# A change to a kernel

A Trainium2 kernel in Tile for eight cores. Each change is traced through the code before it is run; then its result is given, and at the end why.

## The inputs

From the reference program:

~~~python
D_MODEL = 1024
BATCH = 1
SEQ = 256
DEPTH = 2
NORM_EPS = 1e-6
CONV_WIDTH = 4
DN_HEADS = 4
DN_HEAD_DIM = 128
DN_WIDTH = DN_HEADS * DN_HEAD_DIM
DN_CHUNK = 64
MB_HEADS = 4
MB_HEAD_DIM = 128
MB_WIDTH = MB_HEADS * MB_HEAD_DIM
MB_BLOCK = 256
MB_TOP_K = 3
MB_QUERY_BLOCK = 16
MB_SCALE = MB_HEAD_DIM ** -0.5
ROPE_THETA = 500000.0
ROPE_DIMS = MB_HEAD_DIM // 4
LRU_WIDTH = 512
LRU_GROUPS = 8
LRU_GROUP_DIM = LRU_WIDTH // LRU_GROUPS
LRU_C = 8.0
N_BRANCH = 3
FFN_HIDDEN = -(-8 * D_MODEL // (3 * 256)) * 256
IN_SPLIT_WIDTHS = (DN_WIDTH, DN_WIDTH, DN_WIDTH, DN_WIDTH, DN_HEADS, DN_HEADS,
                   MB_WIDTH, MB_WIDTH, MB_WIDTH, LRU_WIDTH, LRU_WIDTH, N_BRANCH * D_MODEL)
IN_COLS = sum(IN_SPLIT_WIDTHS)
kernel_name = 'hybrid_deltanet_moba_rglru_block'
~~~

The reference program's inputs, by name, type and shape, before any split over the cores:

~~~text
x: bfloat16 [1, 256, 1024]
norm_mix: bfloat16 [2, 1024]
w_in: bfloat16 [2, 1024, 7688]
b_gate: bfloat16 [2, 3072]
dn_conv: bfloat16 [2, 4, 1536]
dn_a_log: bfloat16 [2, 4]
dn_dt_bias: bfloat16 [2, 4]
dn_norm: bfloat16 [2, 128]
dn_out: bfloat16 [2, 512, 1024]
mb_out: bfloat16 [2, 512, 1024]
lru_conv_w: bfloat16 [2, 4, 512]
lru_conv_b: bfloat16 [2, 512]
lru_w_r: bfloat16 [2, 8, 64, 64]
lru_b_r: bfloat16 [2, 512]
lru_w_i: bfloat16 [2, 8, 64, 64]
lru_b_i: bfloat16 [2, 512]
lru_lambda: bfloat16 [2, 512]
lru_out: bfloat16 [2, 512, 1024]
w_o: bfloat16 [2, 1024, 1024]
norm_ffn: bfloat16 [2, 1024]
ffn_in: bfloat16 [2, 1024, 5632]
ffn_down: bfloat16 [2, 2816, 1024]
norm_final: bfloat16 [1024]
~~~

## The kernel

This version passes the check below. Parts that the changes do not touch are left out, as marked.

~~~python
import math
import numpy as np
import ml_dtypes
import concourse.bass as bass
from concourse import mybir
BF = mybir.dt.bfloat16
F32 = mybir.dt.float32
I32 = mybir.dt.int32
A = mybir.AluOpType
F = mybir.ActivationFunctionType
AX = mybir.AxisListType
GROUP = [list(range(8))]
ALL = ("core_a", "core_b", "hbm")
T = 256
PRI = 400
TS = 260
HX = 130
EPS = 1e-6
LN_EXP = "natural_log_exp_and_others"
def input_shard_spec():
    return {
        "dn_a_log": (None, ("core_a", "core_b")),
# ... lines 23 to 40 left out
    later = p[None, :] > p[:, None]
# ... lines 42 to 61 left out
def kernel(tc, ins, outs):
# ... lines 63 to 70 left out
    NOSYNC = mybir.DependencyInfo(mybir.DependencyClass.NoSync, mybir.DependencyReason.DATA)
    with tc.sbuf_pool(name="w", bufs=1) as wp, tc.sbuf_pool(name="s", bufs=1) as sp, \
            tc.psum_pool(name="pp", bufs=1) as pp:
        def ps_pj():
            return pp.tile([128, 512], F32, name="pj", tag="pj", bufs=4)
        def ps_dn():
            return pp.tile([128, 512], F32, name="dn", tag="dn", bufs=4)
        last_mm = {}
        def after(i, j, why):
            tc.add_manual_dep(i.ins, j.ins.name, NOSYNC, reason=why)
        def mm(key, o, lhsT, rhs, start, stop, chain=False):
            i = nc.tensor.matmul(o, lhsT, rhs, start=start, stop=stop)
            prev = last_mm.get(id(key))
            if prev is not None and (start or chain):
                after(i, prev[1], "bank order")
            last_mm[id(key)] = (key, i)
            return i
        def group(key, o, pairs):
            n = len(pairs)
            for i, (l, r) in enumerate(pairs):
                mm(key, o, l, r, i == 0, i == n - 1)
        act = nc.scalar.activation
        ts = nc.vector.tensor_scalar
        stt = nc.vector.scalar_tensor_tensor
        tt = nc.vector.tensor_tensor
        def halves(a):
            return a.rearrange("p (h t) -> p h t", h=2)
        def warm(n, behind=None):
            p = ps_dn()
            for _ in range(n):
                i = mm(p, p[:], ones[:], junkw[:], True, True)
                if behind is not None:
                    after(i, behind, "idle")
        tanhs = []
        in_set = [None]
        def ln_exp_set(behind=None):
            if in_set[0] is None or tanhs:
                i = nc.scalar.preload_act_table_set(LN_EXP)
                for j in tanhs + ([behind] if behind is not None else []):
                    after(i, j, "table set")
                tanhs.clear()
                in_set[0] = i
            return in_set[0]
        def tanh_set(*behind):
            i = nc.scalar.preload_act_table_set("exp_and_others")
            for j in behind:
                after(i, j, "table set")
            tanhs.append(i)
            return i
        def act_after(pre, *a, **k):
            i = act(*a, **k)
            after(i, pre, "table set")
            return i
        def tanh(*a, **k):
            i = act(a[0], a[1], F.Tanh, **k)
            tanhs.append(i)
            return i
        x = ins["x"]
        pre = ln_exp_set()
        ones = wp.tile([128, 128], BF, name="ones")
        nc.vector.memset(ones[:], 1.0)
        junkw = wp.tile([128, 512], BF, name="junkw")
        nc.vector.memset(junkw[:], 1.0)
        warm(14)
        xt = sp.tile([128, 2, 1024], BF, name="xt", tag="xg")
        xsrc = x[0].rearrange("(h p) d -> p h d", p=128)
        cb = wp.tile([128, 1056], BF, name="cb")
        rowA = wp.tile([64, 128], BF, name="rowA")
        rowN = wp.tile([8, 128], BF, name="rowN")
        rowB = wp.tile([32, 128], BF, name="rowB")
        adt = wp.tile([1, 4], BF, name="adt")
# ... lines 142 to 152 left out
        ident = cb[:, 0:128]
# ... lines 154 to 158 left out
        cr = wp.tile([32, 512], F32, name="cr")
# ... lines 160 to 162 left out
        phase = [0]
        def load(o, i):
            if phase[0] == 0:
                dq.dma_start(out=o, in_=i)
            else:
                held[phase[0]].append((o, i))
        def release(n, behind):
            for o, i in held[n]:
                d = dq.dma_start(out=o, in_=i)
                tc.add_manual_dep(d.ins, behind.ins.name, mybir.DependencyInfo(
                    mybir.DependencyClass.Sync, mybir.DependencyReason.DATA), reason="loads behind an exchange")
        W = []
        K0, Q0, V0, LY0, LX0, Z0, MV0, MQ0, MK0, G0 = 0, 128, 256, 384, 448, 512, 576, 640, 768, 896
        for l in range(2):
            w = {}
            win = wp.tile([128, 8, 1280], BF, name=f"win{l}")
            wab = wp.tile([128, 8, 8], BF, name=f"wab{l}")
            src = ins["w_in"][l].rearrange("(k p) c -> p k c", p=128)
            def ld(c0, n, off):
                load(win[:, :, c0:c0 + n], src[:, :, bass.ds(off, n)])
            phase[0] = l
# ... lines 184 to 199 left out
            wri = wp.tile([128, 2, 64], BF, name=f"wri{l}")
            load(wri[64:128, 0, :], ins["lru_w_r"][l, 0])
            load(wri[64:128, 1, :], ins["lru_w_i"][l, 0])
            if l == 0:
# ... lines 204 to 207 left out
                load(rowB[25:27, 0:64], ins["dn_norm"][:, :])
# ... lines 209 to 220 left out
            if l == 0:
                xown = wp.tile([128, 2, 128], BF, name="xown")
                load(xown[:], x[0, :, bass.ds(pid * 128, 128)].rearrange("(h p) d -> p h d", p=128))
            phase[0] = 2 * l
            wout = wp.tile([128, 2, 8, 128], BF, name=f"wout{l}")
            load(wout[0:64, 1, :, :], ins["mb_out"][l].rearrange("(s p) d -> p s d", p=64))
            load(wout[64:128, 1, :, :], ins["lru_out"][l].rearrange("(s p) d -> p s d", p=64))
            load(wout[0:64, 0, :, :], ins["dn_out"][l].rearrange("(s p) d -> p s d", p=64))
            wo = wp.tile([128, 8, 128], BF, name=f"wo{l}")
            load(wo[:], ins["w_o"][l].rearrange("(k p) d -> p k d", p=128))
            wfi = wp.tile([128, 8, 704], BF, name=f"wfi{l}")
# ... lines 232 to 234 left out
            wfd = wp.tile([128, 3, 1024], BF, name=f"wfd{l}")
# ... lines 236 to 240 left out
        nf = wp.tile([128, 256], BF, name="nf")
        nfs = ins["norm_final"].rearrange("(f c) -> f c", f=4)
        load(nf[:], nfs.unsqueeze(0).to_broadcast([32, 4, 256]))
        epsc = wp.tile([128, 1], F32, name="epsc")
        nc.vector.memset(epsc[:], EPS)
        cf = wp.tile([128, 512], F32, name="cf")
        tri2 = cf[:, 0:256]
        onesf = cf[:, 128:256]
        strict = cf[:, 256:384]
        identf = cf[:, 384:512]
# ... lines 251 to 254 left out
        grpB = wp.tile([128, 128], F32, name="grpB")
        nc.gpsimd.tensor_copy(grpB[:], cb[:, 928:1056])
        lnh = wp.tile([128, 1], F32, name="lnh")
        nc.vector.memset(lnh[:], math.log(0.5))
        tiny = wp.tile([128, 1], F32, name="tiny")
        nc.vector.memset(tiny[:], 1.0e-30)
        powc = wp.tile([128, 4], F32, name="powc")
        nc.gpsimd.memset(powc[:, 0:2], 0.5)
        nc.gpsimd.memset(powc[:, 2:4], -0.5)
        cs = sp.tile([128, 3, TS], BF, name="cs", bufs=1)
        nc.gpsimd.memset(cs[:, :, 0:4], 0.0)
        lxs = sp.tile([128, TS], BF, name="lxs", bufs=1)
        nc.gpsimd.memset(lxs[:, 0:4], 0.0)
        xs = sp.tile([128, 2, 1024], BF, name="xs", tag="xn", bufs=1)
        st0 = wp.tile([128, 8], F32, name="st0")
        act_after(pre, xs[:, 0, :], xt[:, 0, :], F.Square, accum_out=st0[:, 0:1])
        stt(out=xs[:, 1, 0:512], in0=xt[:, 1, 0:512], scalar=1.0, in1=xt[:, 1, 0:512], op0=A.mult, op1=A.mult, accum_out=st0[:, 1:2])
# ... lines 272 to 279 left out
        colN = wp.tile([128, 8], F32, name="colN")
        colN_i = nc.vector.tensor_copy(colN[:], pca[:, 0:8])
        after(colN_i, xs_i, "tokens first")
        xw = sp.tile([128, 2, 8, HX], BF, name="xw")
# ... lines 284 to 293 left out
        colA = wp.tile([128, 64], F32, name="colA")
# ... lines 295 to 297 left out
        dtv = wp.tile([128, 2, 2], F32, name="dtv")
        nc.vector.memset(dtv[:], 0.0)
        nc.vector.tensor_copy(dtv[:, :, 0], pad[:, 2:4])
        nea = wp.tile([128, 2], F32, name="nea")
        act_after(pre, nea[:], pad[:, 0:2], F.Exp)
        ts(out=nea[:], in0=nea[:], scalar1=-1.0, scalar2=None, op0=A.mult)
        dc = wp.tile([128, 16], F32, name="dc")
        tl = wp.tile([128, 4], F32, name="tl")
# ... lines 306 to 308 left out
        ts(out=tl[:, 2:4], in0=colA[:, 32:34], scalar1=-1.0, scalar2=0.0, op0=A.mult, op1=A.max)
        tt(out=tl[:, 0:2], in0=tl[:, 0:2], in1=tl[:, 2:4], op=A.add)
        ts(out=dc[:, 4:6], in0=tl[:, 0:2], scalar1=4.0, scalar2=None, op0=A.mult)
        ts(out=dc[:, 6:8], in0=tl[:, 0:2], scalar1=-4.0, scalar2=None, op0=A.mult)
        for l in range(2):
            w = W[l]
            diag = wp.tile([128, 12, 128], BF, name=f"diag{l}")
# ... lines 316 to 322 left out
            wab2 = wp.tile([128, 8, 2], BF, name=f"wab2{l}")
            w.update(wab2=wab2)
        def wab_pick(l):
            srcab = W[l]["wab"][:].rearrange("p k (a h) -> p k a h", a=2)[:, :, :, bass.ds(head, 1)]
            i = nc.vector.tensor_copy(W[l]["wab2"][:, :, 0:1], srcab[:, :, 0, :])
            if l == 0:
                after(i, colN_i, "tokens first")
            ts(out=W[l]["wab2"][:, :, 1:2], in0=srcab[:, :, 1, :], scalar1=-1.0, scalar2=None, op0=A.mult)
        wab_pick(0)
        colB = wp.tile([128, 32], F32, name="colB")
        def setup_late():
# ... lines 334 to 339 left out
            for l in range(2):
                ldiag = wp.tile([128, 4, 64], BF, name=f"ldiag{l}")
# ... lines 342 to 345 left out
        xres = sp.tile([128, T], F32, name="xres")
        sel = wp.tile([128, 1024], BF, name="sel")
        def exchange(dst, src):
            with tc.collective(replica_groups=GROUP, shared_outs=[dst[:, 0], dst[:, 1]], sems=2) as cc:
                incs = [cc.remote_dma_broadcast_einops(dst[:, h], src[h], remote_sem=cc.sems[h], repeat="R p f -> S p R f") for h in range(2)]
                for h in range(2):
                    cc.wait_inc(cc.sems[h], incs[h], acquire=[dst[:, h]])
        xsend = []
        for i in range(3):
            t = wp.tile([128, 2, HX], BF, name=f"xsend{i}")
            nc.gpsimd.memset(t[:, :, 128:HX], 0.0)
            xsend.append(t)
        def send_half(h, xr, colw, xb):
            xsq = sp.tile([128, 128], BF, name="xsq", bufs=2)
            c = slice(h * 128, h * 128 + 128)
            act(xsq[:], xr[:, c], F.Square)
            pst = ps_dn()
            mm(pst, pst[:, 0:1], xsq[:], ones[:, 0:1], True, True)
            ts(out=xb[:, h, 0:128], in0=xr[:, c], scalar1=colw, scalar2=None, op0=A.mult)
            nc.vector.tensor_copy(xb[:, h, 128:129], pst[:, 0:1])
        red = [None]
        rb_mm = [None, None]
        def rstd_tiles():
            return sp.tile([128, 6], F32, name="rc", bufs=2), sp.tile([128, T], F32, name="rb")
        def rstd_half(h, xg, rc, rb):
            red[0] = nc.vector.tensor_reduce(out=rc[:, h:h + 1], in_=xg[:, h, :, 128], axis=AX.X, op=A.add)
            p = ln_exp_set()
            act_after(p, rc[:, 4 + h:5 + h], rc[:, h:h + 1], F.Ln, scale=1.0 / 1024, bias=epsc[:])
            act(rc[:, 2 + h:3 + h], rc[:, 4 + h:5 + h], F.Exp, scale=-0.5)
            dg = sp.tile([128, 128], F32, name="dg", bufs=2)
            ps = ps_dn()
            ts(out=dg[:], in0=identf, scalar1=rc[:, 2 + h:3 + h], scalar2=None, op0=A.mult)
            mm(ps, ps[:, 0:128], onesf, dg[:], True, True)
            rb_mm[1] = nc.vector.tensor_copy(rb[:, h * 128:h * 128 + 128], ps[:, 0:128])
        for l in range(2):
          with tc.manual_schedule(engines={nc.tensor.engine}):
# ... lines 382 to 387 left out
            def ab(b, k):
                mm(pab, pab[:, 2 * b:2 * b + 2], xw[:, b, k, 0:128], wab2[:, k, :], k == 0, k == 7)
# ... lines 390 to 396 left out
            else:
# ... lines 398 to 401 left out
                rc, rb = rstd_tiles()
                with tc.high_priority(offset=PRI):
                    for b in range(2):
                        rstd_half(b, xw, rc, rb)
                rcol = rc[:, 2:4]
                release(2, red[0])
            def evac_rb(o, p):
                if rb is None:
                    return act(o, p, F.Copy)
                return tt(out=o, in0=p, in1=rb[:], op=A.mult)
            evac_i = [None]
            def evac(b, ps, n, name):
                t = sp.tile([128, 384], BF, name=f"{name}{b}", tag=f"sv{b}", bufs=4)
                if b == 0:
                    nc.vector.tensor_copy(t[:, 0:n], ps[:, 0:n])
                else:
                    evac_i[0] = act(t[:, 0:n], ps[:, 0:n], F.Copy)
                return t
            def proj(p, o, c0, src, ks):
                for k in ks:
                    if len(src.shape) == 4:
                        mm(p, halves(o), win[:, k, c0:c0 + 128], src[:, :, k, 0:128], k == 0, k == 7)
                    else:
                        mm(p, o, win[:, k, c0:c0 + 128], src[:, k, :], k == 0, k == 7)
            H = slice(64, 128)
            L = slice(0, 64)
            ALLK = range(8)
            tk = sp.tile([128, 3, T], F32, name="tk", bufs=1)
            kq = sp.tile([128, 2, T], BF, name="kq", bufs=1)
            sqkq = sp.tile([128, 2, T], BF, name="sqkq", bufs=1)
            snd2 = sp.tile([128, T], BF, name="snd2", bufs=1)
            pv = ps_pj()
            proj(pv, pv[:, 0:T], V0, xw, ALLK)
            with tc.high_priority(offset=PRI):
                yab = sp.tile([128, 2, 2], F32, name="yab", bufs=1)
# ... lines 437 to 443 left out
                lab = sp.tile([128, 2, 2], F32, name="lab", bufs=1)
# ... lines 445 to 450 left out
                spl = sp.tile([128, 2, 2], F32, name="spl", bufs=1)
# ... lines 452 to 454 left out
                beta = sp.tile([128, 2], F32, name="beta", bufs=1)
                t_set = tanh_set(last_ln)
                act(beta[:], spl[:, :, 1], F.Exp, scale=-1.0)
                gcol = sp.tile([128, 2], F32, name="gcol", bufs=1)
# ... lines 459 to 461 left out
                gm = sp.tile([128, 3, 128], F32, name="gm", bufs=1)
# ... lines 463 to 481 left out
                ee = sp.tile([128, 384], F32, name="ee", bufs=1)
                after(act(ee[:], pe[:, 0:384], F.Exp), sq0, "keys first")
                ssk = sp.tile([128, 6], F32, name="ssk", bufs=1)
# ... lines 485 to 487 left out
                e16 = sp.tile([128, 2, 128], F32, name="e16", bufs=1)
                eof = sp.tile([128, 2, 128], F32, name="eof", bufs=1)
# ... lines 490 to 492 left out
                nud = sp.tile([128, 2, 128], BF, name="nud", bufs=1)
                nuo = sp.tile([128, 2, 128], BF, name="nuo", bufs=1)
                nld = sp.tile([128, 2, 128], BF, name="nld", bufs=1)
                nao = sp.tile([128, 2, 128], BF, name="nao", bufs=1)
                for b in range(2):
                    nud_i = stt(out=nud[:, b, :], in0=pks[b][:, 0:128], scalar=ssk[:, 4 + b:5 + b], in1=e16[:, b, :], op0=A.mult, op1=A.mult)
            if l:
                xn = sp.tile([128, 8, T], BF, name="xn", tag="xn", bufs=1)
# ... lines 501 to 510 left out
            vs = sp.tile([128, T], BF, name="vs", bufs=1)
            stt(out=vs[:], in0=tk[:, 2, :], scalar=1.0, in1=pv[:, T:2 * T], op0=A.add, op1=A.mult)
            evac_rb(lxs[:, 4:TS], plx[:, 0:T])
            with tc.high_priority(offset=PRI):
                nrm = sp.tile([128, 2], F32, name="nrm", bufs=1)
# ... lines 516 to 526 left out
                dpos = sp.tile([128, 2], F32, name="dpos", bufs=1)
# ... lines 528 to 569 left out
            qk = sp.tile([128, 2, T], BF, name="qk", bufs=1)
            act(qk[:].rearrange("p a t -> p (a t)"), pmq[:], F.Copy)
            group(plx, plx[H, T:2 * T], [(w["ldiag"][H, j, :], lxs[H, 1 + j:1 + j + T]) for j in range(4)])
            xc = sp.tile([128, T], BF, name="xc", bufs=1)
            act(xc[H, :], plx[H, T:2 * T], F.Identity, bias=colB[H, 17 + l:18 + l])
            gy = sp.tile([128, 2, T], F32, name="gy", bufs=1)
# ... lines 576 to 587 left out
            vb = sp.tile([128, 2, 128], BF, name="vb", bufs=1)
# ... lines 589 to 594 left out
            r2 = sp.tile([32, 2, T], F32, name="r2", bufs=1)
            nc.gpsimd.tensor_tensor(out=r2[:], in0=qk[0:32], in1=cosT.unsqueeze(1).to_broadcast([32, 2, T]), op=A.mult)
            r1 = sp.tile([32, 2, T], F32, name="r1", bufs=1)
# ... lines 598 to 614 left out
            tr = sp.tile([128, 2, T], F32, name="tr", bufs=1)
            tanh(tr[H, 0, :], pri[H, 0:T], scale=0.5, bias=dc[H, l:l + 1])
            tanh(tr[H, 1, :], pri[H, T:2 * T], scale=0.5, bias=dc[H, 2 + l:3 + l])
            la = sp.tile([128, 4, T], F32, name="la", bufs=1)
# ... lines 619 to 622 left out
            ui = sp.tile([128, T], F32, name="ui", bufs=1)
# ... lines 624 to 637 left out
            sm = sp.tile([128, 384], F32, name="sm", bufs=1)
            mx = sp.tile([128, 6], F32, name="mx", bufs=1)
            sc = 128 ** -0.5
            pn = sp.tile([128, 384], BF, name="pn", bufs=1)
# ... lines 642 to 663 left out
            zm = sp.tile([128, 2, 128], BF, name="zm", bufs=1)
            def zproj(b, ks):
                for k in ks:
                    mm(pzm, pzm[:, b * 128:(b + 1) * 128], xn[:, k, b * 128:(b + 1) * 128] if l else xn[:, b, k, 0:128], win[:, k, Z0:Z0 + 128], k == 0, k == 7)
# ... lines 668 to 670 left out
            tz = sp.tile([128, 2, 64], F32, name="tz", bufs=1)
            tanh(tz[:], zm[:, :, 0:64], scale=0.5)
            zg = sp.tile([128, 2, 64], F32, name="zg", bufs=1)
            stt(out=zg[:], in0=tz[:], scalar=1.0, in1=zm[:, :, 0:64], op0=A.add, op1=A.mult)
            m0 = sp.tile([128, 512], BF, name="m0", bufs=1)
            m1 = sp.tile([128, 256], BF, name="m1", bufs=1)
# ... lines 677 to 693 left out
            hs = sp.tile([128, T], F32, name="hs", bufs=1)
            nc.vector.tensor_tensor_scan(hs[H, :], la[H, 0, :], ui[H, :], 0.0, op0=A.mult, op1=A.add)
            stt(out=snd2[H, :], in0=gy[H, 0, :], scalar=0.5, in1=hs[H, :], op0=A.mult, op1=A.mult)
            tg = sp.tile([128, 3, T], BF, name="tg", bufs=1)
            pgs = {}
            def gate(b, ks=ALLK):
                if b not in pgs:
                    pgs[b] = ps_pj()
                proj(pgs[b], pgs[b][:, 0:T], G0 + 128 * b, xn, ks)
            with tc.high_priority(offset=PRI):
# ... lines 704 to 706 left out
                rv = sp.tile([128, 128], BF, name="rv", bufs=1)
                tt(out=rv[:], in0=vb[:, 1, :], in1=ps[:, 0:128], op=A.subtract)
            gate(1, range(4))
            with tc.high_priority(offset=PRI):
                ps2 = ps_dn()
                group(ps2, ps2[:, 0:128], [(t22, m1[:, 128:256])])
                mt = sp.tile([128, 128], BF, name="mt", bufs=1)
# ... lines 714 to 723 left out
            eq = sp.tile([128, 2], F32, name="eq", bufs=1)
            ts(out=eq[:], in0=psq[:, 0:2], scalar1=16.0 * 128 * EPS * 0.25, scalar2=16.0 * 128 * EPS * EPS, op0=A.mult, op1=A.add)
            ppt = ps_pj()[:].bitcast(BF)
            for i in range(3):
                nc.tensor.transpose(ppt[:, i * 128:(i + 1) * 128], pn[:, i * 128:(i + 1) * 128], ident)
            pT = sp.tile([128, 384], BF, name="pT", bufs=1)
# ... lines 730 to 734 left out
            with tc.high_priority(offset=PRI):
                ssq = sp.tile([128, 6], F32, name="ssq", bufs=1)
                jk = sp.tile([128, 2, 128], BF, name="jk", bufs=1)
                for b in range(2):
                    act(jk[:, b, :], po[:, b * 128:(b + 1) * 128], F.Square, accum_out=ssq[:, b:b + 1])
                stt(out=ssq[:, 2:4], in0=ssq[:, 0:2], scalar=1.0 / 128, in1=eq[:], op0=A.mult, op1=A.add)
                act_after(root_set, ssq[:, 2:4], ssq[:, 2:4], F.Ln)
                head_i = act(ssq[:, 4:6], ssq[:, 2:4], F.Exp, scale=-0.5)
                og = sp.tile([128, 2, 64], BF, name="og", bufs=1)
                for b in range(2):
                    stt(out=og[:, b, :], in0=po[:, b * 128:b * 128 + 64], scalar=ssq[:, 4 + b:5 + b], in1=zg[:, b, :], op0=A.mult, op1=A.mult)
            gate(2)
            with tc.high_priority(offset=PRI):
                pso = ps_dn()[:].bitcast(BF)
                for b in range(2):
                    nc.tensor.transpose(pso[0:64, b * 128:(b + 1) * 128], og[:, b, :], ident)
                snd = sp.tile([64, T], BF, name="snd", bufs=1)
                ts(out=snd[:], in0=pso[0:64, 0:T], scalar1=dc[0:64, 14 + l:15 + l], scalar2=None, op0=A.mult)
            if l == 0:
# ... lines 754 to 756 left out
                nc.vector.tensor_copy(xres[:], px[:, 0:256])
            gate(0)
            for b in (1, 2, 0):
                after(tanh(tg[:, b, :], pgs[b][:, 0:T], scale=0.5, bias=dc[:, 8 + 3 * l + b:9 + 3 * l + b]), head_i, "table set")
            ml = sp.tile([128, 8, T], BF, name="ml", tag="ml", bufs=1)
            dn8 = sp.tile([64, 8, T], BF, name="dn8", bufs=1)
            with tc.collective(replica_groups=GROUP, shared_outs=[ml[:], dn8[:]], sems=2) as cc:
                ra, rd = cc.sems
                inca = cc.remote_dma_broadcast_einops(ml[:], snd2[:], remote_sem=ra, repeat="R p f -> S p R f")
                incd = cc.remote_dma_broadcast_einops(dn8[:], snd[:], remote_sem=rd, repeat="R p f -> S p R f")
                cc.wait_inc(ra, inca, acquire=[ml[:]])
                cc.wait_inc(rd, incd, acquire=[dn8[:]])
            wout = w["wout"]
            mix = sp.tile([128, T], BF, name="mix", bufs=1)
            tmpm = sp.tile([128, T], BF, name="tmpm", bufs=2)
            pym = ps_pj()
            group(pym, pym[:, 0:T], [(wout[0:64, 1, s, :], ml[0:64, s, :]) for s in range(8)])
            stt(out=mix[:], in0=tg[:, 1, :], scalar=1.0, in1=pym[:, 0:T], op0=A.add, op1=A.mult)
            pyl = ps_pj()
            group(pyl, pyl[:, 0:T], [(wout[64:128, 1, s, :], ml[64:128, s, :]) for s in range(8)])
            stt(out=tmpm[:], in0=tg[:, 2, :], scalar=1.0, in1=pyl[:, 0:T], op0=A.add, op1=A.mult)
            tt(out=mix[:], in0=mix[:], in1=tmpm[:], op=A.add)
            tmpm = sp.tile([128, T], BF, name="tmpm", bufs=2)
            mixb = sp.tile([128, T], BF, name="mixb", bufs=1)
            mg = sp.tile([128, 2, 8, 128], BF, name="mg", tag="mg", bufs=1)
            pyds = [ps_pj(), ps_pj()]
            for h in range(2):
                c = slice(h * 128, h * 128 + 128)
                group(pyds[h], pyds[h][:, 0:128], [(wout[0:64, 0, s, :], dn8[:, s, c]) for s in range(8)])
            for h in range(2):
                c = slice(h * 128, h * 128 + 128)
                stt(out=tmpm[:, c], in0=tg[:, 0, c], scalar=1.0, in1=pyds[h][:, 0:128], op0=A.add, op1=A.mult)
                mixi = tt(out=mixb[:, c], in0=mix[:, c], in1=tmpm[:, c], op=A.add)
            warm(10)
            if l == 0:
                after(nc.vector.memset(sel[:], 0.0), mixi, "later")
                ts(out=sel[:, bass.ds(pid * 128, 128)], in0=ident, scalar1=2.0, scalar2=None, op0=A.mult)
                for i in range(12):
                    c0 = 8 + 8 * (i // 4) + 4 + i % 4
                    after(ts(out=W[1]["diag"][:, i, :], in0=ident, scalar1=colA[:, c0:c0 + 1], scalar2=None, op0=A.mult), mixi, "later")
                for i in range(4):
                    after(ts(out=W[1]["ldiag"][64:128, i, :], in0=cb[64:128, 64:128], scalar1=colB[64:128, 13 + i:14 + i], scalar2=None, op0=A.mult), mixi, "later")
# ... lines 799 to 801 left out
            xm = sp.tile([128, T], F32, name="xm")
            for h in range(2):
                group(pwos[h], pwos[h][:, 0:128], [(w["wo"][:, k, :], mg[:, h, k, :]) for k in range(8)])
            for h in range(2):
                c = slice(h * 128, h * 128 + 128)
                stt(out=xm[:, c], in0=pwos[h][:, 0:128], scalar=0.5, in1=xres[:, c], op0=A.mult, op1=A.add)
                send_half(h, xm, colB[:, l:l + 1], xsend[l])
            pds = [ps_pj() for _ in range(4)]
            def toks(a, i):
                return a[:, i // 2 * 128:i // 2 * 128 + 128]
            def split(a):
                return a.rearrange("p (S h a) -> p h S a", h=2, a=16)
            def merged(a):
                return a.rearrange("p (h S a) -> p h S a", h=2, a=16)
            if l:
                xhi = sp.tile([128, T], BF, name="xhi", bufs=1)
                nc.gpsimd.tensor_copy(merged(xhi[:]), split(xm[:]))
                xlo = sp.tile([128, T], BF, name="xlo", bufs=1)
                nc.gpsimd.tensor_tensor(out=merged(xlo[:]), in0=split(xm[:]), in1=merged(xhi[:]), op=A.subtract)
                for i in range(4):
                    mm(pds[i], pds[i][:], toks(xhi[:], i), sel[:, i % 2 * 512:i % 2 * 512 + 512], True, False)
                for i in range(4):
                    mm(pds[i], pds[i][:], toks(xlo[:], i), sel[:, i % 2 * 512:i % 2 * 512 + 512], False, False)
            warm(1 if l else 9)
            xg = sp.tile([128, 2, 8, HX], BF, name="xg", tag="xg")
            exchange(xg, [xsend[l][:, 0], xsend[l][:, 1]])
            pfs = []
            ms = (128, 128, 96)
            def ffn_in(j, i, ks):
                m = ms[j]
                if ks[0] == 0:
                    pfs.append(ps_dn())
                p = pfs[2 * j + i]
                for k in ks:
                    mm(p, halves(p[0:m, 0:T]), w["wfi"][:, k, i * 352 + j * 128:i * 352 + j * 128 + m], xg[:, :, k, 0:128], k == 0, k == 7)
            pfs.append(ps_dn())
            for h in range(2):
                group(pfs[0], pfs[0][:, h * 128:h * 128 + 128], [(w["wfi"][:, k, 0:128], xg[:, h, k, 0:128]) for k in range(8)])
            rc, rf = rstd_tiles()
            with tc.high_priority(offset=PRI):
                rstd_half(0, xg, rc, rf)
            ffn_in(0, 1, range(2))
            with tc.high_priority(offset=PRI):
                rstd_half(1, xg, rc, rf)
            if l == 0:
                release(1, red[0])
            ffn_in(0, 1, range(2, 8))
            at = sp.tile([128, 3, T], BF, name="at", bufs=1)
            wfd = w["wfd"]
            part = sp.tile([128, 8 * T], BF, name="part", tag="xn", bufs=1)
# ... lines 852 to 854 left out
            for j, m in enumerate(ms):
                yy = sp.tile([128, 2, T], F32, name="yy", bufs=2)
                tf = sp.tile([128, T], F32, name="tf", bufs=2)
# ... lines 858 to 867 left out
                else:
                    stt(out=at[0:m, j, :], in0=tf[0:m], scalar=1.0, in1=yy[0:m, 1, :], op0=A.add, op1=A.mult)
            def down(j, i):
                m = ms[j]
                if l:
                    mm(pds[i], pds[i][:], toks(at[0:m, j, :], i), wfd[0:m, j, i % 2 * 512:i % 2 * 512 + 512], False, j == 2)
                    return
                for q in range(4):
                    sl = i % 2 * 4 + q
                    mm(pds[i], pds[i][:, q * 128:(q + 1) * 128], wfd[0:m, j, sl * 128:(sl + 1) * 128], at[0:m, j, i // 2 * 128:i // 2 * 128 + 128], j == 0 and q == 0, j == 2 and q == 3, True)
            for j in range(2):
                for i in range(4):
                    down(j, i)
            for i in range(4):
                down(2, i)
                if i % 2 == 0:
                    nc.vector.tensor_copy(part[:, i * 512:(i + 1) * 512], pds[i][:])
                else:
                    act(part[:, i * 512:(i + 1) * 512], pds[i][:], F.Copy)
            warm(8)
            if l == 0:
                rec = sp.tile([128, 2, 8, 128], BF, name="rec", tag="ml", bufs=1)
                with tc.collective(replica_groups=GROUP, shared_outs=[rec[:, 0], rec[:, 1]], sems=2) as cc:
                    incs = [cc.remote_dma_broadcast_einops(rec[:, h], part[:, h * 1024:(h + 1) * 1024].rearrange("p (s f) -> p s f", s=8),
                                                           remote_sem=cc.sems[h], rearrange="R p S f -> S p R f") for h in range(2)]
                    for h in range(2):
                        cc.wait_inc(cc.sems[h], incs[h], acquire=[rec[:, h]])
                psums = [ps_pj(), ps_pj()]
                xres = sp.tile([128, T], F32, name="xres")
                for h in range(2):
                    group(psums[h], psums[h][:, 0:128], [(ident, rec[:, h, s, :]) for s in range(8)])
                for h in range(2):
                    c = slice(h * 128, h * 128 + 128)
                    stt(out=xres[:, c], in0=psums[h][:, 0:128], scalar=0.5, in1=xm[:, c], op0=A.mult, op1=A.add)
                    send_half(h, xres, colB[:, 2:3], xsend[2])
                warm(8)
                xw = sp.tile([128, 2, 8, HX], BF, name="xw")
                exchange(xw, [xsend[2][:, 0], xsend[2][:, 1]])
            else:
                rec = sp.tile([128, 8, T], BF, name="rec", tag="ml", bufs=1)
                with tc.collective(replica_groups=GROUP, shared_outs=[rec[0:64], rec[64:128]], sems=2) as cc:
                    incs = [cc.remote_dma_broadcast_einops(rec[h * 64:h * 64 + 64], part[:, h * 1024:(h + 1) * 1024], remote_sem=cc.sems[h],
                                                           rearrange="R (S a) (f1 f2) -> S (a f1) R f2", sizes={"f1": 4, "a": 16}) for h in range(2)]
                    for h in range(2):
                        cc.wait_inc(cc.sems[h], incs[h], acquire=[rec[h * 64:h * 64 + 64]])
                psum = ps_pj()
                group(psum, psum[:, 0:T], [(ident, rec[:, s, :]) for s in range(8)])
                ssq = sp.tile([128, 2], F32, name="ssf", bufs=1)
                junk2 = sp.tile([128, T], F32, name="junk2", bufs=1)
# ... lines 917 to 921 left out
                fin = sp.tile([128, T], BF, name="fin", bufs=1)
                nc.vector.scalar_tensor_tensor(out=fin[:], in0=psum[:, 0:T], scalar=ssq[:, 1:2], in1=nf[:], op0=A.mult, op1=A.mult)
                fg = sp.tile([128, 8, T], BF, name="fg", tag="mg", bufs=1)
                ov = out.rearrange("b (R q) (f1 f2) -> b (q f1) R f2", q=32, f1=4)
                with tc.collective(replica_groups=GROUP, shared_outs=[fg[0:64], fg[64:128]], sems=2) as cc:
# ... lines 927 to 930 left out
                    for hh in range(2):
                        cc.wait_inc(cc.sems[hh], incs[hh], acquire=[fg[hh * 64:hh * 64 + 64]])
                for hh in range(2):
                    (nc.sync if hh == 0 else nc.scalar).dma_start(out=ov[0, hh * 64:hh * 64 + 64], in_=fg[hh * 64:hh * 64 + 64, :, :])
~~~

## The check

Each version is built for the chip and then run in the instruction-level simulator with its race detector on. The run must end, and the outputs must be finite and agree with the reference within bounds. A version can fail by a data race, a semaphore race, a deadlock, NaN or inf, wrong values, a read of memory that it has not written, or a refusal by the build. The simulator fills memory that was never written with NaN and refuses most reads of bytes that still belong to an earlier tile. Tile gives a tile its slot at its first write; tiles of one tag take their slots in the order in which the code first writes them, while other ready work may be reordered; a deadlock over slots is found when the kernel is built. The race detector takes semaphore waits and drains, with what follows from them, as order. Queue order serves between TensorE's matmuls and transposes, except in the row-tile case below; on another engine it does not order a compute instruction's write after an earlier compute instruction's read, whatever the distance. It also counts as data races, when nothing orders them, two engines on one PSUM bank and 32-partition quadrant, reads included; two matmuls from different row tiles of one tiling mode into one bank and quadrant; and two Pool instructions in which different Q7 cores both read or both write the same 16 partitions, the cores being counted from each operand's start partition. A wait on an engine's compute instruction covers its earlier compute instructions. Most reads of SBUF or PSUM bytes last written under another tensor's name are refused, padding included.

## Change 1, to the kernel above

~~~diff
--- before.py
+++ after.py
@@ -205,7 +205,7 @@
                 load(rowB[9:17, 64:128], ins["lru_conv_w"].rearrange("l j p -> (l j) p"))
                 for c, nm in ((17, "lru_conv_b"), (19, "lru_b_r"), (21, "lru_b_i")):
                     load(rowB[c:c + 2, 64:128], ins[nm][:, :])
-                load(rowB[25:27, 0:64], ins["dn_norm"][:, :])
+                load(rowB[25:27, :].rearrange("l (h c) -> l h c", h=2), ins["dn_norm"][:, :].unsqueeze(1).to_broadcast([2, 2, 64]))
                 load(rowB[0:2, :], ins["norm_ffn"][:, bass.ds(pid * 128, 128)])
                 load(rowB[2:3, :], ins["norm_mix"][1:2, bass.ds(pid * 128, 128)])
                 load(rowB[3:9, :], ins["b_gate"].rearrange("l (b c) -> (l b) c", b=3)[:, bass.ds(pid * 128, 128)])
@@ -225,7 +225,8 @@
             wout = wp.tile([128, 2, 8, 128], BF, name=f"wout{l}")
             load(wout[0:64, 1, :, :], ins["mb_out"][l].rearrange("(s p) d -> p s d", p=64))
             load(wout[64:128, 1, :, :], ins["lru_out"][l].rearrange("(s p) d -> p s d", p=64))
-            load(wout[0:64, 0, :, :], ins["dn_out"][l].rearrange("(s p) d -> p s d", p=64))
+            for h in range(2):
+                load(wout[h * 64:h * 64 + 64, 0, :, :], ins["dn_out"][l].rearrange("(s p) d -> p s d", p=64))
             wo = wp.tile([128, 8, 128], BF, name=f"wo{l}")
             load(wo[:], ins["w_o"][l].rearrange("(k p) d -> p k d", p=128))
             wfi = wp.tile([128, 8, 704], BF, name=f"wfi{l}")
@@ -355,28 +356,32 @@
             t = wp.tile([128, 2, HX], BF, name=f"xsend{i}")
             nc.gpsimd.memset(t[:, :, 128:HX], 0.0)
             xsend.append(t)
-        def send_half(h, xr, colw, xb):
-            xsq = sp.tile([128, 128], BF, name="xsq", bufs=2)
-            c = slice(h * 128, h * 128 + 128)
-            act(xsq[:], xr[:, c], F.Square)
+        def send(xr, colw, xb):
             pst = ps_dn()
-            mm(pst, pst[:, 0:1], xsq[:], ones[:, 0:1], True, True)
-            ts(out=xb[:, h, 0:128], in0=xr[:, c], scalar1=colw, scalar2=None, op0=A.mult)
-            nc.vector.tensor_copy(xb[:, h, 128:129], pst[:, 0:1])
+            xsq = sp.tile([128, T], BF, name="xsq", bufs=1)
+            for h in range(2):
+                c = slice(h * 128, h * 128 + 128)
+                ts(out=xb[:, h, 0:128], in0=xr[:, c], scalar1=colw, scalar2=None, op0=A.mult)
+                act(xsq[:, c], xr[:, c], F.Square)
+            for h in range(2):
+                mm(pst, pst[:, h:h + 1], xsq[:, h * 128:h * 128 + 128], ones[:, 0:1], True, True)
+            nc.vector.tensor_copy(xb[:, 1, 128:130], pst[:, 0:2])
         red = [None]
         rb_mm = [None, None]
-        def rstd_tiles():
-            return sp.tile([128, 6], F32, name="rc", bufs=2), sp.tile([128, T], F32, name="rb")
-        def rstd_half(h, xg, rc, rb):
-            red[0] = nc.vector.tensor_reduce(out=rc[:, h:h + 1], in_=xg[:, h, :, 128], axis=AX.X, op=A.add)
+        def rstd(xg):
+            rc = sp.tile([128, 6], F32, name="rc", bufs=2)
+            rb = sp.tile([128, T], F32, name="rb")
+            red[0] = nc.vector.tensor_reduce(out=rc[:, 0:2], in_=xg[:, 1, :, 128:130].rearrange("p r c -> p c r"), axis=AX.X, op=A.add)
             p = ln_exp_set()
-            act_after(p, rc[:, 4 + h:5 + h], rc[:, h:h + 1], F.Ln, scale=1.0 / 1024, bias=epsc[:])
-            act(rc[:, 2 + h:3 + h], rc[:, 4 + h:5 + h], F.Exp, scale=-0.5)
-            dg = sp.tile([128, 128], F32, name="dg", bufs=2)
-            ps = ps_dn()
-            ts(out=dg[:], in0=identf, scalar1=rc[:, 2 + h:3 + h], scalar2=None, op0=A.mult)
-            mm(ps, ps[:, 0:128], onesf, dg[:], True, True)
-            rb_mm[1] = nc.vector.tensor_copy(rb[:, h * 128:h * 128 + 128], ps[:, 0:128])
+            act_after(p, rc[:, 4:6], rc[:, 0:2], F.Ln, scale=1.0 / 1024, bias=epsc[:])
+            act(rc[:, 2:4], rc[:, 4:6], F.Exp, scale=-0.5)
+            dg = sp.tile([128, 2, 128], F32, name="dg", bufs=1)
+            for h in range(2):
+                ps = ps_dn()
+                ts(out=dg[:, h, :], in0=identf, scalar1=rc[:, 2 + h:3 + h], scalar2=None, op0=A.mult)
+                mm(ps, ps[:, 0:128], onesf, dg[:, h, :], True, True)
+                rb_mm[1] = nc.vector.tensor_copy(rb[:, h * 128:h * 128 + 128], ps[:, 0:128])
+            return rc, rb
         for l in range(2):
           with tc.manual_schedule(engines={nc.tensor.engine}):
             w = W[l]
@@ -385,6 +390,7 @@
             wab2 = w["wab2"]
             pab = ps_dn()
             pk = ps_dn()
+            pv = ps_pj()
             def ab(b, k):
                 mm(pab, pab[:, 2 * b:2 * b + 2], xw[:, b, k, 0:128], wab2[:, k, :], k == 0, k == 7)
             if l == 0:
@@ -399,10 +405,13 @@
                     for k in range(8):
                         ab(b, k)
                     group(pk, pk[:, b * 128:b * 128 + 128], [(win[:, k, K0:K0 + 128], xw[:, b, k, 0:128]) for k in range(8)])
-                rc, rb = rstd_tiles()
-                with tc.high_priority(offset=PRI):
-                    for b in range(2):
-                        rstd_half(b, xw, rc, rb)
+                    if b == 0:
+                        group(pv, pv[:, 0:128], [(win[:, k, V0:V0 + 128], xw[:, 0, k, 0:128]) for k in range(8)])
+                for k in range(8):
+                    if k == 4:
+                        with tc.high_priority(offset=PRI):
+                            rc, rb = rstd(xw)
+                    mm(pv, pv[:, 128:256], win[:, k, V0:V0 + 128], xw[:, 1, k, 0:128], k == 0, k == 7)
                 rcol = rc[:, 2:4]
                 release(2, red[0])
             def evac_rb(o, p):
@@ -430,8 +439,8 @@
             kq = sp.tile([128, 2, T], BF, name="kq", bufs=1)
             sqkq = sp.tile([128, 2, T], BF, name="sqkq", bufs=1)
             snd2 = sp.tile([128, T], BF, name="snd2", bufs=1)
-            pv = ps_pj()
-            proj(pv, pv[:, 0:T], V0, xw, ALLK)
+            if l == 0:
+                proj(pv, pv[:, 0:T], V0, xw, ALLK)
             with tc.high_priority(offset=PRI):
                 yab = sp.tile([128, 2, 2], F32, name="yab", bufs=1)
                 if l:
@@ -723,6 +732,20 @@
                 mm(psq, psq[:, b:b + 1], sqkq[:, 1, b * 128:(b + 1) * 128], ones[:, 0:1], True, True)
             eq = sp.tile([128, 2], F32, name="eq", bufs=1)
             ts(out=eq[:], in0=psq[:, 0:2], scalar1=16.0 * 128 * EPS * 0.25, scalar2=16.0 * 128 * EPS * EPS, op0=A.mult, op1=A.add)
+            with tc.high_priority(offset=PRI):
+                ssq = sp.tile([128, 6], F32, name="ssq", bufs=1)
+                jk = sp.tile([128, 2, 128], BF, name="jk", bufs=1)
+                pos = sp.tile([128, 2, 128], F32, name="pos", bufs=1)
+                nc.vector.tensor_copy(pos[:].rearrange("p b c -> p (b c)"), po[:, 0:256])
+                for b in range(2):
+                    stt(out=jk[:, b, :], in0=pos[:, b, :], scalar=1.0, in1=pos[:, b, :], op0=A.mult, op1=A.mult, accum_out=ssq[:, b:b + 1])
+                stt(out=ssq[:, 2:4], in0=ssq[:, 0:2], scalar=1.0 / 128, in1=eq[:], op0=A.mult, op1=A.add)
+                act_after(root_set, ssq[:, 2:4], ssq[:, 2:4], F.Ln)
+                head_i = act(ssq[:, 4:6], ssq[:, 2:4], F.Exp, scale=-0.5)
+                og = sp.tile([128, 2, 64], BF, name="og", bufs=1)
+                for b in range(2):
+                    stt(out=og[:, b, :], in0=pos[:, b, 0:64], scalar=ssq[:, 4 + b:5 + b], in1=zg[:, b, :], op0=A.mult, op1=A.mult)
+            gate(2)
             ppt = ps_pj()[:].bitcast(BF)
             for i in range(3):
                 nc.tensor.transpose(ppt[:, i * 128:(i + 1) * 128], pn[:, i * 128:(i + 1) * 128], ident)
@@ -733,69 +756,57 @@
             group(pov, pov[0:64, 128:256], [(zm[:, 0, 64:128], pT[:, 0:128]), (zm[:, 1, 64:128], pT[:, 128:256])])
             act(snd2[0:64, :], pov[0:64, 0:256], F.Copy)
             with tc.high_priority(offset=PRI):
-                ssq = sp.tile([128, 6], F32, name="ssq", bufs=1)
-                jk = sp.tile([128, 2, 128], BF, name="jk", bufs=1)
-                for b in range(2):
-                    act(jk[:, b, :], po[:, b * 128:(b + 1) * 128], F.Square, accum_out=ssq[:, b:b + 1])
-                stt(out=ssq[:, 2:4], in0=ssq[:, 0:2], scalar=1.0 / 128, in1=eq[:], op0=A.mult, op1=A.add)
-                act_after(root_set, ssq[:, 2:4], ssq[:, 2:4], F.Ln)
-                head_i = act(ssq[:, 4:6], ssq[:, 2:4], F.Exp, scale=-0.5)
-                og = sp.tile([128, 2, 64], BF, name="og", bufs=1)
-                for b in range(2):
-                    stt(out=og[:, b, :], in0=po[:, b * 128:b * 128 + 64], scalar=ssq[:, 4 + b:5 + b], in1=zg[:, b, :], op0=A.mult, op1=A.mult)
-            gate(2)
-            with tc.high_priority(offset=PRI):
                 pso = ps_dn()[:].bitcast(BF)
                 for b in range(2):
-                    nc.tensor.transpose(pso[0:64, b * 128:(b + 1) * 128], og[:, b, :], ident)
-                snd = sp.tile([64, T], BF, name="snd", bufs=1)
-                ts(out=snd[:], in0=pso[0:64, 0:T], scalar1=dc[0:64, 14 + l:15 + l], scalar2=None, op0=A.mult)
+                    nc.tensor.transpose(pso[b * 64:b * 64 + 64, 0:128], og[:, b, :], ident)
+                snd = sp.tile([128, 128], BF, name="snd", bufs=1)
+                ts(out=snd[:], in0=pso[:, 0:128], scalar1=dc[:, 14 + l:15 + l], scalar2=None, op0=A.mult)
             if l == 0:
                 px = ps_dn()[:].bitcast(BF)
                 for hh in range(2):
                     nc.tensor.transpose(px[:, hh * 128:hh * 128 + 128], xown[:, hh, :], ident)
-                nc.vector.tensor_copy(xres[:], px[:, 0:256])
             gate(0)
-            for b in (1, 2, 0):
+            for b in (1, 0, 2):
                 after(tanh(tg[:, b, :], pgs[b][:, 0:T], scale=0.5, bias=dc[:, 8 + 3 * l + b:9 + 3 * l + b]), head_i, "table set")
             ml = sp.tile([128, 8, T], BF, name="ml", tag="ml", bufs=1)
-            dn8 = sp.tile([64, 8, T], BF, name="dn8", bufs=1)
-            with tc.collective(replica_groups=GROUP, shared_outs=[ml[:], dn8[:]], sems=2) as cc:
-                ra, rd = cc.sems
-                inca = cc.remote_dma_broadcast_einops(ml[:], snd2[:], remote_sem=ra, repeat="R p f -> S p R f")
-                incd = cc.remote_dma_broadcast_einops(dn8[:], snd[:], remote_sem=rd, repeat="R p f -> S p R f")
-                cc.wait_inc(ra, inca, acquire=[ml[:]])
-                cc.wait_inc(rd, incd, acquire=[dn8[:]])
+            dn8 = sp.tile([128, 8, 128], BF, name="dn8", bufs=1)
+            with tc.collective(replica_groups=GROUP, shared_outs=[ml[L], dn8[:], ml[H]], sems=3) as cc:
+                pairs = ((ml[L], snd2[L, :]), (dn8[:], snd[:]), (ml[H], snd2[H, :]))
+                incs = [cc.remote_dma_broadcast_einops(d, q, remote_sem=cc.sems[i], repeat="R p f -> S p R f") for i, (d, q) in enumerate(pairs)]
+                for i, (d, q) in enumerate(pairs):
+                    cc.wait_inc(cc.sems[i], incs[i], acquire=[d])
+            if l == 0:
+                after(nc.vector.tensor_copy(xres[:], px[:, 0:256]), head_i, "later")
             wout = w["wout"]
             mix = sp.tile([128, T], BF, name="mix", bufs=1)
             tmpm = sp.tile([128, T], BF, name="tmpm", bufs=2)
-            pym = ps_pj()
-            group(pym, pym[:, 0:T], [(wout[0:64, 1, s, :], ml[0:64, s, :]) for s in range(8)])
+            pym = ps_dn()
+            group(pym, pym[:, 0:T], [(wout[L, 1, s, :], ml[L, s, :]) for s in range(8)])
             stt(out=mix[:], in0=tg[:, 1, :], scalar=1.0, in1=pym[:, 0:T], op0=A.add, op1=A.mult)
-            pyl = ps_pj()
-            group(pyl, pyl[:, 0:T], [(wout[64:128, 1, s, :], ml[64:128, s, :]) for s in range(8)])
-            stt(out=tmpm[:], in0=tg[:, 2, :], scalar=1.0, in1=pyl[:, 0:T], op0=A.add, op1=A.mult)
+            pyds = [ps_dn(), ps_pj()]
+            for s in range(8):
+                for h in range(2):
+                    q = slice(h * 64, h * 64 + 64)
+                    mm(pyds[h], pyds[h][:, 0:128], wout[q, 0, s, :], dn8[q, s, :], s == 0, s == 7)
+            for h in range(2):
+                c = slice(h * 128, h * 128 + 128)
+                stt(out=tmpm[:, c], in0=tg[:, 0, c], scalar=1.0, in1=pyds[h][:, 0:128], op0=A.add, op1=A.mult)
             tt(out=mix[:], in0=mix[:], in1=tmpm[:], op=A.add)
             tmpm = sp.tile([128, T], BF, name="tmpm", bufs=2)
             mixb = sp.tile([128, T], BF, name="mixb", bufs=1)
             mg = sp.tile([128, 2, 8, 128], BF, name="mg", tag="mg", bufs=1)
-            pyds = [ps_pj(), ps_pj()]
+            pyls = [ps_pj(), ps_pj()]
             for h in range(2):
                 c = slice(h * 128, h * 128 + 128)
-                group(pyds[h], pyds[h][:, 0:128], [(wout[0:64, 0, s, :], dn8[:, s, c]) for s in range(8)])
+                group(pyls[h], pyls[h][:, 0:128], [(wout[H, 1, s, :], ml[H, s, c]) for s in range(8)])
             for h in range(2):
                 c = slice(h * 128, h * 128 + 128)
-                stt(out=tmpm[:, c], in0=tg[:, 0, c], scalar=1.0, in1=pyds[h][:, 0:128], op0=A.add, op1=A.mult)
+                stt(out=tmpm[:, c], in0=tg[:, 2, c], scalar=1.0, in1=pyls[h][:, 0:128], op0=A.add, op1=A.mult)
                 mixi = tt(out=mixb[:, c], in0=mix[:, c], in1=tmpm[:, c], op=A.add)
-            warm(10)
+            warm(7)
             if l == 0:
                 after(nc.vector.memset(sel[:], 0.0), mixi, "later")
                 ts(out=sel[:, bass.ds(pid * 128, 128)], in0=ident, scalar1=2.0, scalar2=None, op0=A.mult)
-                for i in range(12):
-                    c0 = 8 + 8 * (i // 4) + 4 + i % 4
-                    after(ts(out=W[1]["diag"][:, i, :], in0=ident, scalar1=colA[:, c0:c0 + 1], scalar2=None, op0=A.mult), mixi, "later")
-                for i in range(4):
-                    after(ts(out=W[1]["ldiag"][64:128, i, :], in0=cb[64:128, 64:128], scalar1=colB[64:128, 13 + i:14 + i], scalar2=None, op0=A.mult), mixi, "later")
                 wab_pick(1)
             exchange(mg, [mixb[:, 0:128], mixb[:, 128:256]])
             pwos = [ps_pj(), ps_pj()]
@@ -805,7 +816,7 @@
             for h in range(2):
                 c = slice(h * 128, h * 128 + 128)
                 stt(out=xm[:, c], in0=pwos[h][:, 0:128], scalar=0.5, in1=xres[:, c], op0=A.mult, op1=A.add)
-                send_half(h, xm, colB[:, l:l + 1], xsend[l])
+            send(xm, colB[:, l:l + 1], xsend[l])
             pds = [ps_pj() for _ in range(4)]
             def toks(a, i):
                 return a[:, i // 2 * 128:i // 2 * 128 + 128]
@@ -816,13 +827,9 @@
             if l:
                 xhi = sp.tile([128, T], BF, name="xhi", bufs=1)
                 nc.gpsimd.tensor_copy(merged(xhi[:]), split(xm[:]))
-                xlo = sp.tile([128, T], BF, name="xlo", bufs=1)
-                nc.gpsimd.tensor_tensor(out=merged(xlo[:]), in0=split(xm[:]), in1=merged(xhi[:]), op=A.subtract)
                 for i in range(4):
                     mm(pds[i], pds[i][:], toks(xhi[:], i), sel[:, i % 2 * 512:i % 2 * 512 + 512], True, False)
-                for i in range(4):
-                    mm(pds[i], pds[i][:], toks(xlo[:], i), sel[:, i % 2 * 512:i % 2 * 512 + 512], False, False)
-            warm(1 if l else 9)
+            warm(1 if l else 4)
             xg = sp.tile([128, 2, 8, HX], BF, name="xg", tag="xg")
             exchange(xg, [xsend[l][:, 0], xsend[l][:, 1]])
             pfs = []
@@ -834,18 +841,17 @@
                 p = pfs[2 * j + i]
                 for k in ks:
                     mm(p, halves(p[0:m, 0:T]), w["wfi"][:, k, i * 352 + j * 128:i * 352 + j * 128 + m], xg[:, :, k, 0:128], k == 0, k == 7)
-            pfs.append(ps_dn())
-            for h in range(2):
-                group(pfs[0], pfs[0][:, h * 128:h * 128 + 128], [(w["wfi"][:, k, 0:128], xg[:, h, k, 0:128]) for k in range(8)])
-            rc, rf = rstd_tiles()
-            with tc.high_priority(offset=PRI):
-                rstd_half(0, xg, rc, rf)
-            ffn_in(0, 1, range(2))
-            with tc.high_priority(offset=PRI):
-                rstd_half(1, xg, rc, rf)
+            pfs += [ps_dn(), ps_dn()]
+            for h in range(2):
+                for i in range(2):
+                    group(pfs[i], pfs[i][:, h * 128:h * 128 + 128], [(w["wfi"][:, k, i * 352:i * 352 + 128], xg[:, h, k, 0:128]) for k in range(8)])
+            with tc.high_priority(offset=PRI):
+                rc, rf = rstd(xg)
             if l == 0:
                 release(1, red[0])
-            ffn_in(0, 1, range(2, 8))
+                for i in (0, 1, 2, 3, 8, 9, 10, 11):
+                    c0 = 8 + 8 * (i // 4) + 4 + i % 4
+                    after(nc.gpsimd.tensor_scalar(out=W[1]["diag"][:, i, :], in0=ident, scalar1=colA[:, c0:c0 + 1], scalar2=1.0, op0=A.mult, op1=A.mult), red[0], "later")
             at = sp.tile([128, 3, T], BF, name="at", bufs=1)
             wfd = w["wfd"]
             part = sp.tile([128, 8 * T], BF, name="part", tag="xn", bufs=1)
@@ -875,16 +881,17 @@
                 for q in range(4):
                     sl = i % 2 * 4 + q
                     mm(pds[i], pds[i][:, q * 128:(q + 1) * 128], wfd[0:m, j, sl * 128:(sl + 1) * 128], at[0:m, j, i // 2 * 128:i // 2 * 128 + 128], j == 0 and q == 0, j == 2 and q == 3, True)
-            for j in range(2):
-                for i in range(4):
-                    down(j, i)
             for i in range(4):
-                down(2, i)
-                if i % 2 == 0:
-                    nc.vector.tensor_copy(part[:, i * 512:(i + 1) * 512], pds[i][:])
-                else:
-                    act(part[:, i * 512:(i + 1) * 512], pds[i][:], F.Copy)
-            warm(8)
+                down(0, i)
+            for h in range(2):
+                for j in (1, 2):
+                    for i in (2 * h, 2 * h + 1):
+                        down(j, i)
+                i = 2 * h
+                nc.vector.tensor_copy(part[:, i * 512:(i + 1) * 512], pds[i][:])
+                i += 1
+                act(part[:, i * 512:(i + 1) * 512], pds[i][:], F.Copy)
+            warm(6)
             if l == 0:
                 rec = sp.tile([128, 2, 8, 128], BF, name="rec", tag="ml", bufs=1)
                 with tc.collective(replica_groups=GROUP, shared_outs=[rec[:, 0], rec[:, 1]], sems=2) as cc:
@@ -899,10 +906,15 @@
                 for h in range(2):
                     c = slice(h * 128, h * 128 + 128)
                     stt(out=xres[:, c], in0=psums[h][:, 0:128], scalar=0.5, in1=xm[:, c], op0=A.mult, op1=A.add)
-                    send_half(h, xres, colB[:, 2:3], xsend[2])
-                warm(8)
+                send(xres, colB[:, 2:3], xsend[2])
+                warm(4)
                 xw = sp.tile([128, 2, 8, HX], BF, name="xw")
                 exchange(xw, [xsend[2][:, 0], xsend[2][:, 1]])
+                for i in range(4, 8):
+                    c0 = 8 + 8 * (i // 4) + 4 + i % 4
+                    nc.gpsimd.tensor_scalar(out=W[1]["diag"][:, i, :], in0=ident, scalar1=colA[:, c0:c0 + 1], scalar2=1.0, op0=A.mult, op1=A.mult)
+                for i in range(4):
+                    nc.gpsimd.tensor_scalar(out=W[1]["ldiag"][64:128, i, :], in0=cb[64:128, 64:128], scalar1=colB[64:128, 13 + i:14 + i], scalar2=1.0, op0=A.mult, op1=A.mult)
             else:
                 rec = sp.tile([128, 8, T], BF, name="rec", tag="ml", bufs=1)
                 with tc.collective(replica_groups=GROUP, shared_outs=[rec[0:64], rec[64:128]], sems=2) as cc:
~~~

### Trace

1. Hunks in order.
   - `rowB[25:27, :]` takes `dn_norm` twice; `wout[64:128, 0]` gets a second copy of `dn_out`.
   - `send_half`/`rstd_half` become `send`/`rstd`: tags xsq, dg, rc, rb; PSUM tag dn; xsend columns 128:130 of half 1.
   - Layer 1 runs the V projection around `rstd`; `pv` is taken earlier (tag pj).
   - The head norm moves before `ppt`, through a new SBUF tile `pos`; `gate(2)` moves with it.
   - `snd` becomes [128,128] and `dn8` [128,8,128]; the exchange has three semaphores. `pym` and `pyds[0]` go to tag dn, and the mixing order changes.
   - `xlo` is dropped, FFN groups and `down` are reordered, warm counts change.
   - Layer 1's `diag` and `ldiag` builds move from VectorE to Pool, in two batches.

2. `rowB`. The destination view of rows 25:27 is [2,2,64]; the source is `dn_norm` [2,64] broadcast to [2,2,64]. The printed loads into columns 64:128 use rows 9:17 and 17:23, so nothing overlaps. `dc[:, 14 + l:15 + l]` is now read on all 128 partitions. The line that writes `dc[:, 14:16]` is not printed (`setup_late` is partly left out), so no finding rests on it.

3. `send`. For h=0 and h=1, `mm(pst, pst[:, h:h + 1], ...)` is a single matmul with start set. The second clears the bank's bits but not column 0's data, and no later matmul accumulates there. `tensor_copy(xb[:, 1, 128:130], pst[:, 0:2])` puts both token halves' sums in half 1. HX=130, so column 129 is the last. Half 0's tail keeps the memset zeros, so every byte sent is written.

4. `rstd` reads `xg[:, 1, :, 128:130]` as "p c r" and reduces r, giving `rc[:, 0:2]`. Column h holds half h's tokens, as before. Ln writes 4:6 and Exp writes 2:4; `rcol = rc[:, 2:4]` still fits. Values agree.

5. Layer 1's `pv`. Half 0 completes its eight matmuls. Half 1 starts at k=0, clearing bits only, and continues at k=4 after `rstd`. The `rstd` matmuls go to other banks. Live dn tiles are pab, pk and two `ps`, which is four. Does TensorE's fixed order trap itself? The `rstd` matmul waits on the reduce, Ln, Exp and `ts`, all of which depend only on the exchange and on layer 0's table users. There is no cycle. Layer 0 still writes all of `pv` under `if l == 0`.

6. Head norm. `pos` is written from `po` before its reads; `eq` and `zg` come earlier in the code. `jk` is bf16 with an fp32 `accum_out`, the same form as the initial `stt` on xt. Where `root_set` is assigned is not printed. `pos` costs 1 KiB, but dn8 falls from 4 to 2 KiB per partition and xlo and half of snd go, so space shrinks.

7. Tag pj around `gate(2)`: pgs[1], possibly psq, pgs[2], ppt, possibly pov (the allocations of psq and pov are unseen), then pgs[0]. pgs[0] would wait for ppt, whose reader is the pT evacuation and depends only on the transposes. The gate tanhs wait on `head_i`, whose printed inputs precede ppt. No cycle shows.

8. `pso`. Transpose b writes partitions b*64 to b*64+63, columns 0:128: two column tiles, contiguous even runs. `ts` reads 128 partitions × 128 columns, all written. `snd[b*64+d, t]` is og[t, b, d].

9. `pyds`. h=0 uses row tile 0:64 into a dn bank and h=1 row tile 64:128 into a pj bank. Do two row tiles meet in one bank? `pyds = [ps_dn(), ps_pj()]` gives different banks; `pym` (L) and `pyls` (H) have their own live tiles. In a reused bank an evacuation lies between the two row tiles. This closes. `wout[q, 0, s, :]` for h=1 is the new copy.

10. Three-way exchange. Pairs are ml[L], dn8 and ml[H], each with its own semaphore, increment and wait. The sum becomes MoBA + DeltaNet + LRU: the same three terms, rounded in another order. px stays live until the `xres` copy behind `head_i`, whose dependencies are all earlier, so dn slots return.

11. FFN. `pfs += [ps_dn(), ps_dn()]` leaves two entries, so `ffn_in(1, 0, ...)` indexes 2 as before. With two `rstd` tiles, dn holds four; those two free on the rb copies. `down` keeps j order 0, 1, 2 for each i, so start and stop stay at the ends. Dropping xlo leaves the residual in bf16 before `part`, itself bf16; a small loss.

12. Pool builds. The first batch, i in (0..3, 8..11), is `nc.gpsimd.tensor_scalar(out=W[1]["diag"][:, i, :], in0=ident, ...)`, SBUF only and from partition 0. Then, after the xw exchange, come i=4..7 in the same form. Directly behind them come four of `nc.gpsimd.tensor_scalar(out=W[1]["ldiag"][64:128, i, :], in0=cb[64:128, 64:128], ...)`. All bytes read (cb, colA, colB) were used by the former VectorE lines. Indices cover 12 and 4 entries.

13. Which Q7 core touches partitions 64..79? For diag, operands start at 0, so core 4 reads `ident` and colA and writes diag there. For ldiag, operands start at 64, so counted from the start partition core 0 reads cb and colB and writes ldiag there. Partitions 80..95 pair core 5 with core 1, and 112..127 pair core 7 with core 3. The race detector counts two such Pool instructions as a data race unless a wait or drain orders them.

14. Is there a wait between them? diag i=7 writes `diag1`, ldiag i=0 writes `ldiag1`. The shared input is cb, read by both, so there is neither RAW, WAR nor WAW and no dependency yields a semaphore. No `after` names them, and a NoSync edge would add no wait. The Trainium skill's GPSIMD page states that consecutive Pool instructions are not a barrier: a core starts N+1 when its own share of N is done, so core 0 may be in ldiag while core 4 is still in diag. The exchange stands before both and does not separate i=7 from ldiag.

15. Could reordering separate them? All eight have inputs ready long before, and they lie adjacent in code order. Any other nearby Pool instruction over 128 partitions from partition 0 would be the same kind of neighbour. Before the change these four ran on VectorE, and every printed Pool operand starts at partition 0, so no printed line had the pairing. Whether the builder itself adds a wait for Q7 overlap is not shown.

16. Weighing. Values, slots, banks and semaphores trace clean. The one open fault is the unsynchronised Pool pair, start 0 against start 64, on partitions 64:128. The unseen `dc` rows are a lesser doubt. The forecast is a data race reported between the `diag` and `ldiag` builds on Pool.

Verdict before the run: it fails with a data race (chance of passing: 33 in 100).

### Result

The version passed the check.

## Why change 1 passed

A near version was refused by the build:

~~~text
AssertionError: scalar_tensor_tensor: in0 and in1 cannot both be in PSUM; an instruction reads at most one non-scalar input from PSUM (copy one to SBUF first)
~~~

From that version to this one:

~~~diff
--- before.py
+++ after.py
@@ -736,6 +736,8 @@
                 ssq = sp.tile([128, 6], F32, name="ssq", bufs=1)
                 jk = sp.tile([128, 2, 128], BF, name="jk", bufs=1)
-                for b in range(2):
-                    stt(out=jk[:, b, :], in0=po[:, b * 128:(b + 1) * 128], scalar=1.0, in1=po[:, b * 128:(b + 1) * 128], op0=A.mult, op1=A.mult, accum_out=ssq[:, b:b + 1])
+                pos = sp.tile([128, 2, 128], F32, name="pos", bufs=1)
+                nc.vector.tensor_copy(pos[:].rearrange("p b c -> p (b c)"), po[:, 0:256])
+                for b in range(2):
+                    stt(out=jk[:, b, :], in0=pos[:, b, :], scalar=1.0, in1=pos[:, b, :], op0=A.mult, op1=A.mult, accum_out=ssq[:, b:b + 1])
                 stt(out=ssq[:, 2:4], in0=ssq[:, 0:2], scalar=1.0 / 128, in1=eq[:], op0=A.mult, op1=A.add)
                 act_after(root_set, ssq[:, 2:4], ssq[:, 2:4], F.Ln)
@@ -743,5 +745,5 @@
                 og = sp.tile([128, 2, 64], BF, name="og", bufs=1)
                 for b in range(2):
-                    stt(out=og[:, b, :], in0=po[:, b * 128:b * 128 + 64], scalar=ssq[:, 4 + b:5 + b], in1=zg[:, b, :], op0=A.mult, op1=A.mult)
+                    stt(out=og[:, b, :], in0=pos[:, b, 0:64], scalar=ssq[:, 4 + b:5 + b], in1=zg[:, b, :], op0=A.mult, op1=A.mult)
             gate(2)
             ppt = ps_pj()[:].bitcast(BF)
~~~

The place most open to refusal is the new square-sum of the head output on VectorE. `po` is a PSUM tile, and a square by `stt` needs it as both `in0` and `in1`. The near version wrote exactly that, `in0=po[...]` and `in1=po[...]`, and was refused: "an instruction reads at most one non-scalar input from PSUM".

This version first runs `nc.vector.tensor_copy(pos[:].rearrange("p b c -> p (b c)"), po[:, 0:256])`, with one PSUM input, and both `stt` loops then read the SBUF tile `pos`. The old `act(..., F.Square, accum_out=...)` read `po` only once, so the rule did not touch it. The later `og` line took one PSUM input before and takes none now.

The rule comes from the message. The Trainium skill's PSUM page agrees: given two PSUM tensor inputs, VectorE reads the second as zeros and reports nothing, so on a chip the sum of squares would be wrong (not run).

The forecast Pool pair, `diag` from partition 0 and `ldiag` from partition 64, was not reported. Likely a wait separates them, since Tile places the semaphores for these compute instructions; which wait is not shown, and the pass settles nothing about the chip.

The trace in hindsight. Step 14 went wrong. It argued that `W[1]["diag"][:, i, :]` and `W[1]["ldiag"][64:128, i, :]` share no written bytes, hence "no dependency yields a semaphore". That assumed without a check that a wait comes only from a byte dependency or from a printed `after`. The core count in step 13 is right, and the hazard it names is real on trn2, but the check reports it only where no wait or drain lies between.

The code prints no explicit semaphore for these compute instructions; Tile places them all, so the missing `after` proved nothing. Step 15 named this very gap, that a wait by the builder was not shown, and step 16 still ranked the race first.

Step 6 passed over the one line that decides legality: it checked that `pos` is written before it is read and never asked why `po` is copied. The quoted `in0=pos[:, b, :]` and `in1=pos[:, b, :]` answer it: both inputs would otherwise lie in PSUM.

To carry over. When a square moves from an activation to a two-input VectorE instruction, check that at most one tensor input lies in PSUM. When Pool builds with different start partitions become neighbours under Tile, do not take a missing printed dependency as proof that no wait separates them.
